# A change to a kernel

A Trainium2 kernel in raw Bass. Each change is traced through the code before it is run; then its result is given, and at the end why.

## The inputs

From the reference program:

~~~python
D_MODEL = 1024
BATCH = 1
SEQ = 512
DEPTH = 1
GRID_W = 64
CTX_LEN = 256
RET_HEADS = 8
RET_QK_DIM = 64
RET_V_DIM = 128
RET_QK_WIDTH = RET_HEADS * RET_QK_DIM
RET_V_WIDTH = RET_HEADS * RET_V_DIM
CHUNK = 128
ROPE_BASE = 10000.0
FOURIER_GROUPS = 4
FOURIER_GROUP_DIM = 128
FOURIER_WIDTH = FOURIER_GROUPS * FOURIER_GROUP_DIM
Q_OFF = 0
K_OFF = Q_OFF + RET_QK_WIDTH
V_OFF = K_OFF + RET_QK_WIDTH
G_OFF = V_OFF + RET_V_WIDTH
F_OFF = G_OFF + RET_V_WIDTH
IN_COLS = F_OFF + FOURIER_WIDTH
N_BRANCHES = 2
FFN_DIM = 2816
CONV_W = 3
N_MOD = 6
EPS = 1e-6
A_GROUPS = 8
A_WIDTH = 1024
A_GROUP_DIM = A_WIDTH // A_GROUPS
N_HEADS = 16
N_KV_HEADS = 4
HEAD_DIM = 64
B_WIDTH = N_HEADS * HEAD_DIM
KV_WIDTH = N_KV_HEADS * HEAD_DIM
WINDOW = 128
BLOCK = 128
N_EXPERTS = 16
CAPACITY_FACTOR = 2
D_EXPERT = 2048
OFF_U = 0
OFF_VA = OFF_U + A_WIDTH
OFF_Q = OFF_VA + A_WIDTH
OFF_K = OFF_Q + B_WIDTH
OFF_VB = OFF_K + KV_WIDTH
OFF_GATE = OFF_VB + KV_WIDTH
_drawn_inputs = setup_inputs
def setup_inputs(seed=0):
    out = dict(first_inputs(seed))
    for name, value in second_inputs(seed + 1).items():
        if name != "x":
            out[name + "_2"] = value
    return out
def setup_inputs(seed=0):
    import zlib
    import numpy as np
    out = dict(_drawn_inputs(seed))
    spreads = {}
    factors = {'b_mod': 4.787,
     'norm1_w': 4.223,
     'b_branch_gate': 8.0,
     'norm2_w': 3.28,
     'conv_b': 8.0,
     'ctx_2': 8.0,
     'c_ctx_2': 6.144,
     'b_ada_2': 5.752,
     'norm1_g_2': 8.0,
     'b_merge_gate_2': 8.0,
     'gmlp_ln_g_2': 8.0,
     'gmlp_ln_b_2': 8.0,
     'b_spatial_2': 8.0,
     'attn_sink_2': 8.0,
     'w_proj_b_2': 3.289,
     'norm2_g_2': 8.0}
    for name, (base, spread) in spreads.items():
        noise = np.random.default_rng([zlib.crc32(name.encode()), seed]).standard_normal(out[name].shape)
        drawn = base * np.exp(spread * noise) if base else spread * noise
        out[name] = __import__('jax').numpy.asarray(drawn.astype(out[name].dtype))
    for name, factor in factors.items():
        out[name] = (out[name] * factor).astype(out[name].dtype)
    return out
~~~

## The kernel

This version passes the check below. Parts that the changes do not touch are left out, as marked.

~~~python
from contextlib import ExitStack
import numpy as np
import concourse.bass as bass
from concourse import mybir
F32 = mybir.dt.float32
F32R = mybir.dt.float32r
ALU = mybir.AluOpType
ACT = mybir.ActivationFunctionType
AX = mybir.AxisListType
P = 128
D = 1024
KT = D // P
# ... lines 13 to 27 left out
NH, NKV, HD = 16, 4, 64
# ... lines 29 to 42 left out
for _name, _w in (("ident", 128), ("mask", 256), ("iota", 64),
# ... lines 44 to 48 left out
def window(i):
    n = i % TT
    b0, b1 = max(n - 1, 0), min(n + 2, TT)
    return i // TT, n, b0, b1, b1 - b0 + CT
def masked(n):
    return [(0, 0)] * (n > 0) + [(min(n, 1) + 1, 1)] * (n < TT - 1)
# ... lines 55 to 60 left out
def turn_bank(i, u):
    return 6 + (u + (window(i)[4] == 4)) % 2
def turns_before(i, by):
    return sum(min(window(j)[4], ACT_TURNS) if by == "A" else max(window(j)[4] - ACT_TURNS, 0)
               for j in range(i))
class Banks:
    def __init__(self):
        self.tiles, self.where, self.units = [], {}, []
    def add(self, name, by, width=1):
# ... lines 70 to 81 left out
    def before(self, name):
        _, _, u, _, w = self.tiles[self.where[name]]
        need = {}
        for v in range(u, u + w):
            for back in range(v - 8, -1, -8):
                if self.units[back] is not None:
                    _, by, _, nth, _ = self.tiles[self.units[back]]
# ... lines 89 to 91 left out
def plan_banks():
    b = Banks()
    def norm(tag):
        b.add(tag, "A")
        b.add((tag, "wide"), "D")
# ... lines 97 to 102 left out
    b.add(("n1", "wide"), "D")
# ... lines 104 to 108 left out
    for i in range(8):
        if i == 4:
            b.add(("nc", "wide"), "D")
# ... lines 112 to 151 left out
    for k in range(KT // 2):
        if k == 2:
            b.add(("n3", "wide"), "D")
        b.add(("cT2", k), "AD"[k % 2])
    for n in range(KT):
# ... lines 157 to 159 left out
        if n >= 6:
            b.add(("nf1" if n == 6 else "nc2", "wide"), "D")
# ... lines 162 to 197 left out
def build_two_blocks(nc, x, c, ctx, w_mod, w_in, ret_decay_f, ret_decay_b, w_ret_out, w_four_out,
# ... lines 199 to 204 left out
    with es:
        def sb(name, *shape):
            return es.enter_context(nc.sbuf_tensor(name, [P, *shape], F32))
# ... lines 208 to 214 left out
        xT = sb("xT", KT, L)
        cst = sb("cst", NCONST)
        mean_ones = sb("mean_ones", P + 1)
        cols = sb("cols", 4, P)
        mod_cols, mod_cols2 = sb("mod_cols", 48, 2), sb("mod_cols2", 48, 2)
        scale_a = sb("scale_a", 3, KT)
        sc_pad = sb("sc_pad", KT, 32)
        small = sb("small", 160)
        ps = es.enter_context(nc.psum_tensor("ps", [P, 8 * 512], F32))
        def const(name):
            a, b = CONST[name]
            return cst[:, a:b]
        ident = const("ident")
        eps_col = small[:, 0:1]
        def at(off, *dims, rounded=False):
            n = int(np.prod(dims))
            assert off + n <= AW, (off, n)
            v = (arena_r if rounded else arena)[:, off:off + n]
            if len(dims) == 2:
                v = v.rearrange("p (a b) -> p a b", a=dims[0])
            if len(dims) == 3:
                v = v.rearrange("p (a b c) -> p a b c", a=dims[0], b=dims[1])
            if len(dims) == 4:
                v = v.rearrange("p (a b c d) -> p a b c d", a=dims[0], b=dims[1], c=dims[2])
            return v
        def slot(i, k):
            return slots[i % SLOTS][:, :].rearrange("p (k n) -> p k n", k=k)
        names = """landed0 landed1 landed2 landed3 landed4 landed5 landed6 landed7 chunk_free tile_full freed_a freed_d consts_in
            vecs_in half_low x_squared_odd ctx_in ctx_t_in first_mods bcast_in dve_chain pool_chain ones_ready silu_ready mods_ready high_ready low_ready
            loads_turn merged_high merged_low branch_high branch_low act_high act_low h_plain
# ... lines 245 to 251 stand in the diff
            yg_ready tok_full tok_squared tok_root tok_recip out_ready rows_in mod_landed0 mod_landed1 mod_landed2""".split()
        S = {n: es.enter_context(nc.semaphore(n)) for n in names}
        FREED = {"A": S["freed_a"], "D": S["freed_d"]}
        def tile(name):
            w = banks.tiles[banks.where[name]][4]
            k = banks.bank(name)
            return ps[:, k * 512:k * 512 + 512 * w]
        filled = []
        def claim(pe, name):
            for by, count in banks.before(name):
                pe.wait_ge(FREED[by], count)
            return tile(name)
        def fill(name, last):
            assert banks.where[name] == len(filled), name
            filled.append(name)
            last.then_inc(S["tile_full"], 1)
        def wait_full(eng, name):
            eng.wait_ge(S["tile_full"], banks.where[name] + 1)
            return tile(name)
        evacuated = {"A": 0, "D": 0}
        def free(name, by, last):
            _, b, _, nth, _ = banks.tiles[banks.where[name]]
            evacuated[by] += 1
            assert b == by and nth == evacuated[by], name
            if last is None:
                nc.vector.sem_inc(FREED[by], 1)
            else:
                last.then_inc(FREED[by], 1)
        def wait_freed(eng, name):
            _, by, _, nth, _ = banks.tiles[banks.where[name]]
# ... lines 282 to 402 left out
        branch_lows = {t: [at(o, k, L, rounded=True) for o, k in v] for t, v in branches.items()}
        norm_tags = ["n1", "nc", "n2", "n3", "nf1", "nc2", "n4"]
        sq8 = at(0, KT, L)
        merged_low = {"m1": at(5120, KT, L, rounded=True), "m2": at(8192, KT, L, rounded=True)}
# ... lines 407 to 427 left out
        hc_highs = [at(0, 4, LC, rounded=True), at(9216, 4, LC, rounded=True)]
        hc_low = at(10240, KT, LC, rounded=True)
# ... lines 430 to 458 left out
        act_low_v = at(0, FT, L, rounded=True)
        act_highs = [at(14336, 4, L, rounded=True), h_high, h_low, at(11264, 2, L, rounded=True)]
        def act_high(k):
            return act_highs[(k + 4) // 8][:, k if k < 4 else (k - 4) % 8, :]
        conv = at(11264, 4, L)
        gelu_a = at(13312, 2, L)
        hc2 = at(14336, KT, LC)
        hc2_slot = high_slot(split.index(chunk_at["in2", 5]))
        hc2_high = slots_r[hc2_slot][:, 0:KT * LC].rearrange("p (k n) -> p k n", k=KT)
        hc2_low = at(14336, KT, LC, rounded=True)
        hc2_parts = (lambda k, a, b: hc2_high[:, k, a:b], lambda k, a, b: hc2_low[:, k, a:b])
        ug = at(0, KT, L)
        va = at(4096, TT, D)
        ln_rows = at(8192, 2, D)
        bs_rows = at(10240, NG, P)
        ws_t = at(11264, NG, P)
        ws_raw = at(12288, NG, P)
        mixed = at(13312, 2, L)
        stats = at(16384, TT, 16)
        q2 = at(4096, KT, L)
        kdup = at(8192, NKV, L)
        krot = at(10240, 2, L)
        rope_cs2 = at(11264, 2, L)
        raw2 = at(12288, 2, L)
        rcos2 = at(13312, 2, L)
        rsin2 = at(16384, 2, L)
        vb = at(11264, TT, NKV * HD)
        kcdup = at(10240, NKV, LC)
        vcx = at(12288, CT, NKV * HD)
        spare, spare_r = slots[high_slot(gate_split - 1)], slots_r[high_slot(gate_split - 1)]
        PW = 5 * P
# ... lines 490 to 497 stand in the diff
        wsel_ts = [at(15360 + 512 * i, L) for i in range(2)]
        xe = at(12288, KT, P)
        y_sb = at(13312, D)
        rt_work = hT[:, 0, :]
        aff_t = hT[:, 1, :]
        rank = at(16384, L)
        chosen = hT[:, 2, :]
        aff = at(17408, TT, NE)
        rt_small = at(17472, 64)
        slot_of = at(17536, TT, NE)
        top8 = at(17600, 8)
        chosen_tok = at(17664, TT, NE)
        route_bias = rt_small[:, 16:32]
        perm_cols = rt_small[:, 32:48].rearrange("p (v r j) -> p v r j", v=2, r=2)
        slot_w = rt_small[:, 48:50]
        hmid = hT[:, 0:4, :].rearrange("p a b -> p (a b)")
        hmid_t = hT[:, 4:8, :].rearrange("p a b -> p (a b)").rearrange("p (k n) -> p k n", k=16)
        def turned_at(it):
            return 4 if it == PAIRS - 1 else 0
        def weighed_at(it):
            return 6 if it == PAIRS - 1 else 0
        g2_row, final_row = at(0, D), at(D, D)
        out_sb = slots[0][:, :].rearrange("p (t d) -> p t d", t=TT)
        squared = slots[1][:, :].rearrange("p (t d) -> p t d", t=TT)
        tok_sums = small[:, 48:52]
        decay = small[:, 8:24]
        sink = small[:, 24:40]
        ea = small[:, 64:80]
        lg = small[:, 80:96]
        qcol = small[:, 96:108].rearrange("p (a b) -> p a b", a=3)
# ... lines 528 to 535 left out
        def _(sp):
# ... lines 537 to 614 left out
        def _(pe):
# ... lines 616 to 661 left out
            def turn(name, parts):
                t = claim(pe, name)
                for o, src in parts:
                    rows = src.shape[0]
                    last = pe.transpose(t[:, o:o + rows], src, ident[0:rows, 0:rows])
# ... lines 667 to 685 left out
            def spread(m, tag, width):
                pe.wait_ge(S["recip_ready"], m + 1)
                t = claim(pe, (tag, "wide"))
                for j in range(width // P):
                    last = pe.matmul(t[:, j * P:(j + 1) * P], recip[:, j:j + 1].broadcast_to([P, P]), ident,
                                     start=True, stop=True)
                fill((tag, "wide"), last)
            def mod_turn(tag, c):
                wait_freed(pe, (tag, c))
                t = claim(pe, (tag, "T", c))
                for j in range(4):
                    last = pe.matmul(t[:, 2 * j:2 * j + 2], m_sb[:, c % 2, j * P:(j + 1) * P],
                                     const("modsel"), start=True, stop=True)
# ... lines 699 to 883 left out
            norm(4, "nf1", L, lambda: feature_tiles(("in2", 1), [("u", 6)], h_parts, c0=2 * P), 6)
            feature_tiles(("in2", 1), [("u", 7)], h_parts, c0=3 * P)
            spread(5, "nc2", LC)
            for hh in range(2):
                token_tiles(("in2", 2 + hh), [("va", hh, t) for t in range(TT)], h_parts)
            pe.wait_ge(S["stage2_in"], 16 * 4)
            for i in range(2):
                turn(("ws", i), [(j * P, ws_raw[:, 4 * i + j, :]) for j in range(4)])
            feature_tiles(("in2", 4), [("q2", 0)], h_parts)
            wait_freed(pe, ("ws", 1))
            for cc in range(TT):
                pe.wait_ge(S["ln_ready"], cc + 1)
                for g in range(NG):
                    t = claim(pe, ("mix", g)) if cc == 0 else tile(("mix", g))
                    last = pe.matmul(t[:, cc * P:(cc + 1) * P], va[:, cc, g * P:(g + 1) * P], ws_t[:, g, :],
                                     start=True, stop=True)
                    if cc == TT - 1:
                        fill(("mix", g), last)
            feature_tiles(("in2", 4), [("q2", i) for i in range(1, 4)], h_parts, c0=P)
            feature_tiles(("in2", 5), [("q2", 4 + i) for i in range(4)], h_parts)
            feature_tiles(("in2", 6), [("k2", i) for i in range(2)], h_parts)
            token_tiles(("in2", 6), [("vb", t) for t in range(TT)], h_parts, c0=256, width=256)
            pe.wait_ge(S["h_ready"], 5 * KT)
            feature_tiles(("in2", 6), [("kc2", 1)], hc2_parts, width=LC, c0=P)
            feature_tiles(("in2", 6), [("kc2", 0)], hc2_parts, width=LC)
            token_tiles(("in2", 6), [("vc2", 0)], hc2_parts, c0=256, width=256)
            def att_scores(i, p):
                kv, n, b0, b1, nb = window(i)
                w = (b1 - b0) * P
                if i:
                    pe.wait_ge(S["exp_done"], 4 * (i - 1) + 2 * p + 2)
# ... lines 915 to 930 stand in the diff
                        if whole and j:
                            continue
                        if j:
                            pe.wait_ge(S["as_half"], 2 * i + p + 1)
                        k0, k1 = j * P, LC if whole else (j + 1) * P
                        last = pe.matmul(ps[:, c + w + k0:c + w + k1], q2[o:o + 64, 2 * kv + p, n * P:(n + 1) * P],
                                         kcdup[o:o + 64, kv, k0:k1], start=True, stop=True)
                        if k1 == LC:
                            last.then_inc(S["as_full"], 1)
            def att_turn(i, u):
                nb = window(i)[4]
                if u >= nb:
                    return
                pe.wait_ge(S["exp_done"], 4 * i + (4 * u + 3) // nb + 1)
                if u >= 2 and u - 2 < ACT_TURNS:
                    pe.wait_ge(S["at_kept_a"], turns_before(i, "A") + u - 1)
                elif u >= 2:
                    pe.wait_ge(S["at_kept_d"], turns_before(i, "D") + u - 1 - ACT_TURNS)
                elif u == 0 and i:
                    pe.wait_ge(S["at_kept_a"], turns_before(i, "A"))
                    pe.wait_ge(S["at_kept_d"], turns_before(i, "D"))
                if turn_bank(i, u) == 7 and u < 2 and i >= 2:
                    pe.wait_ge(S["pv_free"], i - 1)
                t = ps[:, turn_bank(i, u) * 512:(turn_bank(i, u) + 1) * 512]
                for x in range(4):
                    r, b = divmod(4 * u + x, nb)
                    last = pe.transpose(t[:, x * P:(x + 1) * P],
                                        probs2[(4 * i + r) % 6][:, b * P:(b + 1) * P], ident)
                last.then_inc(S["at_full"], 1)
            def att_values(i):
                kv, n, b0, b1, nb = window(i)
                pe.wait_ge(S["at_kept_a"], turns_before(i + 1, "A"))
                pe.wait_ge(S["at_kept_d"], turns_before(i + 1, "D"))
                if i + 1 < UNITS and turn_bank(i + 1, 3) == 7:
                    pe.wait_ge(S["at_kept_d"], turns_before(i + 1, "D") + 1)
                elif i + 1 < UNITS:
                    pe.wait_ge(S["at_kept_a"], turns_before(i + 2, "A"))
                else:
                    pe.wait_ge(S["pv_free"], i)
                t = ps[:, 7 * 512:8 * 512]
                pt = prob_ts[i % 2][:, 0:4 * nb * P].rearrange("p (a g b q) -> p g b a q", a=2, g=2, b=nb)
                for b in range(nb):
                    vals = vb[:, b0 + b, :] if b < b1 - b0 else vcx[:, b - (b1 - b0), :]
                    for g in range(2):
                        pe.matmul(t[64 * g:64 * g + 64, 0:256].rearrange("p (a q) -> p a q", a=2),
                                  vals[:, kv * HD:(kv + 1) * HD], pt[:, g, b, :, :],
                                  start=(b == 0), stop=(b == nb - 1))
                pe.wait_ge(S["r_ready"], i + 1)
                for a in range(2):
                    for g in range(2):
                        r = 2 * a + g
                        last = pe.matmul(t[64 * g:64 * g + 64, 256 + a * P:256 + (a + 1) * P],
                                         rden[:, i % 2, r:r + 1].broadcast_to([P, 64]), ident,
                                         start=True, stop=True)
                        if a == 1:
                            last.then_inc(S["pv_full"], 1)
            def first_gate(n):
# ... lines 988 to 994 stand in the diff
            for i in range(UNITS + 2):
                if i == UNITS // 2:
                    pe.wait_ge(S["kdup_ready"], 2)
                    wait_freed(pe, ("kc2", 1))
                if i < UNITS:
                    att_scores(i, 0)
                if i == 1:
                    wait_freed(pe, ("kc2", 1))
                    wait_freed(pe, ("vc2", 1))
                if i == UNITS:
                    pe.wait_ge(S["exp_done"], 4 * UNITS)
                    first_gate(0)
                if 0 < i <= UNITS:
                    att_turn(i - 1, 0)
                    att_turn(i - 1, 1)
                if i < UNITS:
                    att_scores(i, 1)
                if i == 0:
                    token_tiles(("in2", 6), [("vc2", 1)], hc2_parts, c0=256, width=256, t0=1)
                if 0 < i <= UNITS:
                    for u in range(2, 5):
                        att_turn(i - 1, u)
                if i == UNITS + 1:
                    first_gate(1)
                if i >= 2:
                    att_values(i - 2)
            first_gate(2)
            pe.wait_ge(S["pv_free"], UNITS)
            merge("m2")
            out_proj("out2", "m2", 6, "n4")
# ... lines 1025 to 1033 left out
            for t in range(TT):
                last = pe.transpose(a[0:NE, t * P:(t + 1) * P], aff[:, t, :], ident)
# ... lines 1036 to 1041 left out
            for r in range(2):
                for g in range(2):
                    for i, src in enumerate((scale_a[:, 2, g:KT:2], mod_cols2[:, 24 + g:24 + KT:2, 0])):
                        last = pe.matmul(v[64 * g:64 * g + 64, i, r, :], ident[:, r:P:2], src, start=True, stop=True)
# ... lines 1046 to 1048 left out
            for t in range(TT):
                last = pe.transpose(a[:, t * NE:(t + 1) * NE], chosen[0:NE, t * P:(t + 1) * P], ident[0:NE, 0:NE])
# ... lines 1051 to 1053 left out
            for t in range(TT):
                last = pe.transpose(a[:, t * NE:(t + 1) * NE], rank[0:NE, t * P:(t + 1) * P], ident[0:NE, 0:NE])
            fill("slotT", last)
            def expert_chunk(it, m, rows):
                sl = m % ESLOTS
                loads = sum(queued_parts(n) for n in range(sl, NCH, RAW)) if sl < RAW else int(sl in [i for i, _ in early.values()])
# ... lines 1060 to 1062 left out
            def bank(b, n=1):
                return ps[:, b * 512:(b + n) * 512]
# ... lines 1065 to 1077 left out
            def widen(it, j, first, full):
# ... lines 1079 to 1085 left out
                b0 = 0 if first == 0 else 4
                for r in range(2):
                    start, stop = j + r == 0, j == STEPS - 1 and r == 1
                    for n in range(FQ):
                        la = pe.matmul(bank(b0 + n)[0:64, :], xe[:, 2 * j + r, 0:64],
                                       wa[:, r, n * 512:(n + 1) * 512], start=start, stop=stop)
                        lb = pe.matmul(bank(b0 + n)[64:128, :], xe[:, 2 * j + r, 64:128],
# ... lines 1093 to 1102 left out
            def scatter(it, b0):
                pe.wait_ge(S["y_ready"], 2 * it + 2)
                for d in range(KT):
                    if d >= 4:
                        pe.wait_ge(S["x_added"], KT * it + d - 3)
                    pe.matmul(bank(b0 + d % 4), y_sb[:, d * P:(d + 1) * P], wsel_ts[it % 2],
                              start=True, stop=True).then_inc(S["sc_full"], 1)
            def weigh(it):
                b0 = weighed_at(it)
                pe.wait_ge(S["hmt_ready"], FQ * it + (FQ if b0 else 2))
                if it == 0:
                    pe.wait_ge(S["rank_masked"], 1)
                for t in range(TT):
                    pe.matmul(bank(b0 + 1)[:, 0:2], sels[it % 2][:, t, :], aff[:, t, 2 * it:2 * it + 2],
                              start=(t == 0), stop=(t == TT - 1))
                for e in range(2):
                    pe.matmul(bank(b0)[64 * e:64 * e + 64, :],
                              ident[0:NE, 2 * it + e:2 * it + e + 1].broadcast_to([NE, 64]),
                              rank[0:NE, :], start=True, stop=True).then_inc(S["wsel_full"], 1)
            def turn_hidden(it, n):
                pe.wait_ge(S["hm_ready"], FQ * it + n + 1)
                for r in range(4):
                    last = pe.transpose(bank(n + turned_at(it))[:, r * P:(r + 1) * P],
                                        hmid[:, n * 512 + r:(n + 1) * 512:4], ident)
                last.then_inc(S["hmt_full"], 1)
            def spread_rows(it):
                pe.wait_ge(S["x_added"], KT * it)
                for i, src in enumerate((mod_cols2[:, 40:48, 0], cols[:, 3, V1["final"]:V1["final"] + KT])):
                    for k in range(KT):
                        last = pe.matmul(bank(4 + 2 * i, 2)[:, k * P:(k + 1) * P],
                                         src[:, k:k + 1].broadcast_to([P, P]), ident, start=True, stop=True)
                    last.then_inc(S["rows_full"], 1)
            def turn_rest(t):
                for k in range(KT):
                    pe.matmul(bank(TOKEN_BANKS[t], 2)[:, k * P:(k + 1) * P], xT[:, k, t * P:(t + 1) * P], ident,
# ... lines 1138 to 1199 left out
        def _(act_e):
            A = act_e.activation
            def copy_out(name, dst, func=ACT.Copy, width=512, **kw_):
# ... lines 1203 to 1241 left out
            def round_h(nth, k, high, src):
                act_e.wait_ge(S["h_plain"], KT * nth + k + 1)
                A(high(k, 0, src.shape[2]), src[:, k, :], ACT.Copy).then_inc(S["h_rounded"], 1)
            issued = [0]
            def prepare(name):
                for i in next_splits(issued, name):
# ... lines 1248 to 1253 left out
                    A(slots_r[high_slot(i)][:, 0:n], slots[sl][:, 0:n], ACT.Copy).then_inc(S["high_ready"], 1)
# ... lines 1255 to 1258 left out
            def half_high(kind, i, q):
# ... lines 1260 to 1263 left out
                c = slice(q * SLOT // 2, (q + 1) * SLOT // 2)
                A(slots_r[high_slot(at_split)][:, c], slots[split[at_split] % RAW][:, c], ACT.Copy).then_inc(
# ... lines 1266 to 1279 left out
            def rope_raw(tag, i, g, rawbuf, scale):
# ... lines 1281 to 1283 left out
                copy_out((tag, i), rawbuf[i] if g < 8 else rawbuf[:, i % 2, :], ACT.Copy, scale=scale)
            def branch_highs(tag, p, ks):
                for k in ks:
                    A((h_high, h_low)[p][:, k, :], branch_views[tag][p][:, k, :], ACT.Copy).then_inc(
                        S["branch_high"], 1)
            def merge_gates(tag, vi):
                for i, (kind, part, nq) in enumerate(MERGE):
# ... lines 1291 to 1314 left out
                    if i == 7:
                        wait_full(act_e, (tag, "proj", "a", 1, 3))
                        for k in range(KT):
                            act_e.wait_ge(S["merged_ready"], (0 if tag == "m1" else KT) + k + 1)
                            A(h_high[:, k, :], merge_views[tag][0][:, k, :], ACT.Copy).then_inc(S["merged_high"], 1)
# ... lines 1320 to 1382 left out
            def g_high(q):
# ... lines 1384 to 1389 left out
                c = slice(q * SLOT // 4, (q + 1) * SLOT // 4)
                A(slots_r[high_slot(g_split)][:, c], slots[split[g_split] % RAW][:, c], ACT.Copy).then_inc(
                    S["g_quarter"], 1)
            def keep_head(j, g):
# ... lines 1394 to 1397 left out
                free(("o", j, g), "A", A(obuf[:, 2 * j + g, :], t, ACT.Copy))
# ... lines 1399 to 1460 left out
            def round_act(k):
                act_e.wait_ge(S["act_ready"], k + 1 if k < FT - 2 else FT)
                A(act_high(k), act[:, k, :], ACT.Copy).then_inc(S["act_high"], 1)
# ... lines 1464 to 1485 left out
            def first_high(q):
# ... lines 1487 to 1489 left out
                c = slice(q * SLOT // 4, (q + 1) * SLOT // 4)
                A(slots_r[high_slot(first_in2)][:, c], slots[split[first_in2] % RAW][:, c], ACT.Copy).then_inc(
# ... lines 1492 to 1511 left out
            half_high("in2", 1, 0)
            half_high("in2", 1, 1)
            issued[0] = first_in2 + 2
            square_tiles(4, xT, L)
            for n in range(KT):
                if n % 4 == 0:
                    prepare(("in2", n // 4))
                if n == 6:
                    norm_root(4, "nf1", L)
                if n == 7:
                    act_e.wait_ge(S["ctx_squared"], 1)
                    token_root(5, ctx_sums, CT)
                copy_out(("u", n), ug[:, n, :], ACT.Gelu_apprx_tanh)
            norm_affine(5, hc2, LC, lambda k: scale_a[:, 1, k:k + 1], lambda k: mod_cols2[:, k, 1:2])
            for hh in range(2):
                prepare(("in2", 2 + hh))
                for t in range(TT):
                    copy_out(("va", hh, t), va[:, t, hh * 512:(hh + 1) * 512], ACT.Gelu_apprx_tanh)
                    if hh:
                        act_e.wait_ge(S["ln_stats"], t + 1)
                        A(stats[:, t, 14:15], stats[:, t, 13:14], ACT.Sqrt, bias=eps_col).then_inc(S["ln_root"], 1)
            for i in range(2):
                copy_out(("ws", i), ws_t[:, 4 * i:4 * i + 4, :].rearrange("p a b -> p (a b)"))
            for i in range(8):
                if i == 4:
                    prepare(("in2", 5))
                rope_raw("q2", i, 8 + i, raw2, HD ** -0.5)
                if i == 0:
                    prepare(("in2", 4))
            wait_full(act_e, last_tile["in2", 5])
            for k in range(KT):
# ... lines 1543 to 1550 stand in the diff
            act_e.wait_ge(S["kdup_ready"], 1)
            t = wait_full(act_e, ("kc2", 0))
            for kv in range(2):
                for o in (0, 64):
                    last = A(kcdup[o:o + 64, kv, :], t[64 * kv:64 * kv + 64, 0:LC], ACT.Copy)
            free(("kc2", 0), "A", last)
            copy_out(("vc2", 0), vcx[:, 0, :], width=256)
            def att_exp(i, p):
                kv, n, _, _, nb = window(i)
                act_e.wait_ge(S["nm_ready"], 2 * i + p + 1)
                for g in range(2):
                    r = 2 * p + g
                    c = 3 * 512 * p + g * nb * P
                    j = 4 * i + r
                    if j >= 6:
                        before, rb = divmod(j - 6, 4)
                        nbb = window(before)[4]
                        upto = (rb * nbb + nbb - 1) // 4 + 1
                        act_e.wait_ge(S["at_full"], sum(window(x)[4] for x in range(before)) + upto)
                    if i >= 2:
                        act_e.wait_ge(S["r_ready"], i - 1)
                    A(probs2[j % 6][:, 0:nb * P], ps[:, c:c + nb * P], ACT.Exp,
                      bias=neg_m[:, i % 2, r:r + 1], accum_out=den[:, i % 2, r:r + 1]).then_inc(S["exp_done"], 1)
            def att_sink(i):
                act_e.wait_ge(S["sink_arg"], i + 1)
                act_e.wait_ge(S["exp_done"], 4 * i + 4)
                A(sink_e[:, i % 2, :], sink_t[:, i % 2, :], ACT.Exp).then_inc(S["sink_exp"], 1)
            def att_keep(i, u):
                act_e.wait_ge(S["at_full"], sum(window(x)[4] for x in range(i)) + u + 1)
                A(prob_ts[i % 2][:, 512 * u:512 * u + 512], ps[:, turn_bank(i, u) * 512:(turn_bank(i, u) + 1) * 512],
                  ACT.Copy).then_inc(S["at_kept_a"], 1)
            def gate_high(q):
# ... lines 1583 to 1586 left out
                c = slice(q * SLOT // 4, (q + 1) * SLOT // 4)
                last = A(slots_r[high_slot(gate_split)][:, c], slots[split[gate_split] % RAW][:, c], ACT.Copy)
# ... lines 1589 to 1617 left out
            free("affT", "A", A(aff_t[0:NE, :], wait_full(act_e, "affT")[0:NE, :], ACT.Copy))
# ... lines 1619 to 1624 left out
            def keep_gathered(it):
                for d in range(4):
# ... lines 1627 to 1631 left out
                    last = A(xe[:, d, :], ps[:, 6 * 512 + d * P:6 * 512 + (d + 1) * P], ACT.Identity,
# ... lines 1633 to 1637 left out
            for it in range(PAIRS):
                free_before = LOOP_FREE + it * PAIR_CHUNKS
                if it == PAIRS - 1:
                    for i, dst in enumerate((g2_row, final_row)):
                        act_e.wait_ge(S["rows_full"], i + 1)
                        for hh in range(2):
                            A(dst[:, hh * 512:(hh + 1) * 512], ps[:, (4 + 2 * i + hh) * 512:(5 + 2 * i + hh) * 512],
                              ACT.Copy).then_inc(S["rows_kept"], 1)
                for n in range(FQ):
# ... lines 1647 to 1650 left out
                    A(hmid[:, n * 512:(n + 1) * 512], ps[:, n * 512:(n + 1) * 512], ACT.Silu).then_inc(
                        S["silu_done"], 1)
                for n in range(FQ):
                    act_e.wait_ge(S["hmt_full"], FQ * it + n + 1)
                    A(hmid_t[:, 4 * n:4 * n + 4, :].rearrange("p a b -> p (a b)"),
                      ps[:, (turned_at(it) + n) * 512:(turned_at(it) + n + 1) * 512], ACT.Copy).then_inc(
                          S["hmt_ready"], 1)
                if it + 1 < PAIRS:
                    keep_gathered(it + 1)
                    act_e.wait_ge(S["chunk_free"], free_before + PAIR_CHUNKS)
                    for hh in range(2):
                        A(y_sb[:, hh * 512:(hh + 1) * 512], ps[:, (4 + hh) * 512:(5 + hh) * 512],
                          ACT.Copy).then_inc(S["y_ready"], 1)
            A(small[:, 4:5], eps_col, ACT.Sqrt)
            for t in range(TT):
                act_e.wait_ge(S["tok_full"], 2 * t + 2)
                b = TOKEN_BANKS[t]
                A(squared[:, t, :], ps[:, b * 512:(b + 2) * 512], ACT.Square,
# ... lines 1669 to 1673 left out
        def _(ve):
            chained = [0]
            def link(ins):
                chained[0] += 1
                ins.then_inc(S["dve_chain"], 1)
                ve.wait_ge(S["dve_chain"], chained[0])
            def wide(v, *shape):
                return v.broadcast_to(list(shape))
# ... lines 1682 to 1689 left out
            def half_low(kind, i, q):
                at_split = split.index(chunk_at[kind, i])
                ve.wait_ge(S["quarter_high"], QUARTERS[kind, i] + q + 1)
                c = slice(q * SLOT // 2, (q + 1) * SLOT // 2)
# ... lines 1694 to 1717 left out
            def mod_columns(tag, c):
                cc, vi = (mod_cols, 0) if tag == "mod1" else (mod_cols2, 3)
                b = cols[:, vi, V1["b_mod"] + 4 * c:V1["b_mod"] + 4 * c + 4]
                if (tag, c) in ROW_MODS:
# ... lines 1722 to 1724 left out
                    link(ve.tensor_tensor(v, v, wide(b.unsqueeze(2), P, 4, n), ALU.add))
# ... lines 1726 to 1729 left out
                free((tag, "T", c), "D", ve.tensor_tensor(v, t, wide(b.unsqueeze(3), P, 2, 2, 2), ALU.add))
# ... lines 1731 to 1737 left out
            def mod_scales(tag, which):
                cc, vi = (mod_cols, 0) if tag == "mod1" else (mod_cols2, 3)
                for i in which:
# ... lines 1741 to 1743 left out
                    if tag == "mod2" and i == 0:
                        link(last)
# ... lines 1746 to 1748 left out
            def norm_recip(m, tag, width):
# ... lines 1750 to 1754 left out
                if m:
                    wait_full(ve, (norm_tags[m - 1], "wide"))
                ve.reciprocal(recip[:, 0:n], root[:, 0:n]).then_inc(S["recip_ready"], 1)
            def norm_scale(m, tag, src, dst, width, weight=None, split_h=None):
                r = wait_full(ve, (tag, "wide"))[:, 0:width]
# ... lines 1760 to 1771 left out
                free((tag, "wide"), "D", None)
            def rope_halves(tag, i, g, cs, rawbuf, rsinbuf, rcosbuf, dst):
# ... lines 1774 to 1781 left out
                link(last)
                ve.wait_ge(S["rope_cos"], g + 1)
                ve.tensor_tensor(dst, rsinbuf[:, i % 2, :], rcosbuf[:, i % 2, :], ALU.add).then_inc(S["q_ready"], 1)
            def centred(name, dst):
                t = wait_full(ve, name).rearrange("p (h e) -> p h e", e=DV)
                link(ve.tensor_reduce(negmean[:, 0:4], t, AX.X, ALU.add))
                link(ve.tensor_scalar(negmean[:, 4:8], negmean[:, 0:4], -1.0 / DV, None, ALU.mult))
                free(name, "D", ve.tensor_tensor(dst.rearrange("p (h e) -> p h e", e=DV), t,
                                                 wide(negmean[:, 4:8].unsqueeze(2), P, 4, DV), ALU.add))
# ... lines 1791 to 1832 left out
            def projected(tag, cc):
                prepare((tag, 0))
                if tag == "out2":
                    ve.wait_ge(S["router_in"], 16)
                    ve.tensor_tensor(sc_pad[:, :, NE:2 * NE], sc_pad[:, :, 0:NE],
                                     wide(scale_a[:, 2, :].unsqueeze(2), P, KT, NE), ALU.mult).then_inc(
# ... lines 1839 to 1864 left out
            def first_low(q):
                c = slice(q * SLOT // 2, (q + 1) * SLOT // 2)
# ... lines 1867 to 1896 left out
            link(last)
# ... lines 1898 to 1904 left out
            for d in range(2):
                for t in range(CT):
                    ve.tensor_tensor(kw[:, d, t, :].rearrange("p (h e) -> p h e", e=DK),
                                     kc[:, t, :].rearrange("p (h e) -> p h e", e=DK),
                                     wide(ctxw[:, d, t, :].unsqueeze(2), P, H1, DK), ALU.mult).then_inc(
# ... lines 1910 to 1922 left out
                        free("S", "D", ve.tensor_copy(state[:, :, :, :].rearrange("p d j e -> p (d j e)"), ss))
            def finish_head(j, g):
                wait_freed(ve, ("var", j, g))
                link(ve.reciprocal(rinvs[j][g], rinvs[j][g]))
# ... lines 1927 to 1942 left out
            for q in range(4):
                ve.wait_ge(S["g_quarter"], q + 1)
                c = slice(q * SLOT // 4, (q + 1) * SLOT // 4)
# ... lines 1946 to 1995 left out
            for j in range(UPN):
                for n in range(4):
# ... lines 1998 to 2000 left out
                    link(ve.scalar_tensor_tensor(conv[:, n, 1:L], t[:, 0:L - 1], cols[:, 1, f:f + 1],
# ... lines 2002 to 2026 left out
            for n in range(KT):
                residual([("down", n)], 40, mod_cols, n)
                for q in {0: (0,), KT - 1: (1, 2, 3)}.get(n, ()):
                    ve.wait_ge(S["quarter_high"], QUARTERS["in2", 0] + q + 1)
                    c = slice(q * SLOT // 4, (q + 1) * SLOT // 4)
# ... lines 2032 to 2057 left out
            for t in range(TT):
# ... lines 2059 to 2061 left out
                link(last)
                ve.bn_aggr(stats[:, t, 12:14], stats[:, t, 0:12]).then_inc(S["ln_stats"], 1)
                ve.wait_ge(S["ln_stats"], t + 1)
                link(ve.tensor_scalar(stats[:, t, 15:16], stats[:, t, 12:13], -1.0, None, ALU.mult))
                link(ve.scalar_tensor_tensor(va[:, t, :], va[:, t, :], stats[:, t, 15:16], ln_rows[:, 0, :],
                                             ALU.add, ALU.mult))
                ve.wait_ge(S["ln_root"], t + 1)
                link(ve.reciprocal(stats[:, t, 14:15], stats[:, t, 14:15]))
                ve.scalar_tensor_tensor(va[:, t, :], va[:, t, :], stats[:, t, 14:15], ln_rows[:, 1, :],
                                        ALU.mult, ALU.add).then_inc(S["ln_ready"], 1)
            for g in range(NG):
                t = wait_full(ve, ("mix", g)).rearrange("p (c q) -> p c q", q=P)
                if g >= 2:
                    ve.wait_ge(S["ya_ready"], g - 1)
                free(("mix", g), "D", ve.tensor_tensor(
                    mixed[:, g % 2, :].rearrange("p (c q) -> p c q", q=P), t,
                    wide(bs_rows[:, g, :].unsqueeze(1), P, TT, P), ALU.add))
            ve.wait_ge(S["ya_ready"], NG)
            for i in range(8):
                if i % 4 == 0:
                    prepare(("in2", 4 + i // 4))
                rope_halves("q2", i, 8 + i, rope_cs2, raw2, rsin2, rcos2, q2[:, i, :])
            for k in range(KT):
                low_h(4, k, *hc2_parts, hc2)
            for i in range(2):
                rope_halves("k2", i, 16 + i, rope_cs2, raw2, rsin2, rcos2, krot[:, i, :])
            ve.wait_ge(S["q_ready"], 18)
            for kv in range(NKV):
                for o in (0, 64):
                    last = ve.tensor_copy(kdup[o:o + 64, kv, :],
                                          krot[64 * (kv % 2):64 * (kv % 2) + 64, kv // 2, :])
                if kv % 2:
# ... lines 2094 to 2102 stand in the diff
                    ve.wait_ge(S["sink_exp"], i - 1)
                ve.scalar_tensor_tensor(neg_m[:, i % 2, 2 * p:2 * p + 2], tops[:, p, :], -1.0, nsink[:, h:h + 2],
                                        ALU.mult, ALU.min).then_inc(S["nm_ready"], 1)
                if p:
                    ve.wait_ge(S["nm_ready"], 2 * i + 2)
                    ve.tensor_tensor(sink_t[:, i % 2, :], neg_m[:, i % 2, :], sink[:, 4 * kv:4 * kv + 4],
                                     ALU.add).then_inc(S["sink_arg"], 1)
            def att_recip(i):
                ve.wait_ge(S["sink_exp"], i + 1)
                if i >= 2:
                    ve.wait_ge(S["pv_full"], 2 * (i - 1))
                link(ve.tensor_tensor(rden[:, i % 2, :], den[:, i % 2, :], sink_e[:, i % 2, :], ALU.add))
                ve.reciprocal(rden[:, i % 2, :], rden[:, i % 2, :]).then_inc(S["r_ready"], 1)
            def att_keep(i, u):
                if u >= window(i)[4]:
                    return
                ve.wait_ge(S["at_full"], sum(window(x)[4] for x in range(i)) + u + 1)
                ve.tensor_copy(prob_ts[i % 2][:, 512 * u:512 * u + 512],
                               ps[:, turn_bank(i, u) * 512:(turn_bank(i, u) + 1) * 512]).then_inc(S["at_kept_d"], 1)
            def att_out(i):
                kv, n = window(i)[:2]
                t = ps[:, 7 * 512:8 * 512].rearrange("p (m a q) -> p m a q", m=2, a=2)
                v = q2[:, 2 * kv:2 * kv + 2, n * P:(n + 1) * P]
                ve.wait_ge(S["pv_full"], 2 * (i + 1))
                link(ve.tensor_copy(v, t[:, 0, :, :]))
                ve.tensor_tensor(v, v, t[:, 1, :, :], ALU.mult).then_inc(S["pv_free"], 1)
            def gate_low(q):
                sl = split[gate_split] % RAW
                ve.wait_ge(S["high_ready"], gate_split + 1)
                c = slice(q * SLOT // 4, (q + 1) * SLOT // 4)
                last = ve.tensor_tensor(slots_r[sl][:, c], slots[sl][:, c],
# ... lines 2134 to 2136 left out
            def late_context_keys():
                ve.wait_ge(S["kdup_ready"], 2)
                t = wait_full(ve, ("kc2", 1))
                for kv in (2, 3):
                    for o in (0, 64):
                        last = ve.tensor_copy(kcdup[o:o + 64, kv, :], t[64 * (kv % 2):64 * (kv % 2) + 64, 0:LC])
# ... lines 2143 to 2164 left out
            wait_full(ve, ("nc2", "wide"))
# ... lines 2166 to 2169 left out
            free("router", "D", ve.tensor_tensor(aff, r, wide(recip[:, 0:TT].unsqueeze(2), P, TT, NE), ALU.mult))
            wait_freed(ve, "router")
            link(ve.tensor_tensor(aff, aff, wide(route_bias.unsqueeze(1), P, TT, NE), ALU.add))
            link(ve.tensor_reduce(top, aff, AX.X, ALU.max))
            ve.tensor_tensor(aff, aff, wide(top.unsqueeze(2), P, TT, NE), ALU.subtract).then_inc(
                S["row_ready"], 1)
            ve.wait_ge(S["aff_exp"], 1)
            link(ve.tensor_reduce(rt_small[:, 4:8], aff, AX.X, ALU.add))
            link(ve.reciprocal(rt_small[:, 4:8], rt_small[:, 4:8]))
            ve.tensor_tensor(aff, aff, wide(rt_small[:, 4:8].unsqueeze(2), P, TT, NE), ALU.mult).then_inc(
                S["aff_ready"], 1)
            src = wait_full(ve, "affT")[0:NE, :]
            for i in range(CAP // 8):
                link(ve.max(top8[0:NE, :], src))
# ... lines 2184 to 2188 left out
                else:
                    link(ins)
# ... lines 2191 to 2202 left out
            def select(it):
                if it >= 2:
                    ve.wait_ge(S["wsel_full"], 2 * (it - 1))
                for e in range(2):
                    last = ve.tensor_tensor(sels[it % 2][:, :, 64 * e:64 * e + 64],
                                            wide(const("iota").unsqueeze(1), P, TT, CAP),
                                            wide(slot_of[:, :, 2 * it + e].unsqueeze(2), P, TT, CAP), ALU.is_equal)
                last.then_inc(S["sel_ready"], 1)
            def keep_gathered(it):
# ... lines 2212 to 2214 left out
                for d in range(4, 8):
                    j, r = divmod(d, 2)
                    last = ve.tensor_scalar(xe[:, d, :], ps[:, 6 * 512 + d * P:6 * 512 + (d + 1) * P],
# ... lines 2218 to 2220 left out
            def weighed(it):
# ... lines 2222 to 2224 left out
                b0 = weighed_at(it)
                ve.tensor_copy(slot_w[0:64, 0:1], bank(b0 + 1)[0:64, 0:1])
                link(ve.tensor_copy(slot_w[64:128, 0:1], bank(b0 + 1)[64:128, 1:2]))
                ve.tensor_scalar(wsel_ts[it % 2], bank(b0), const("slotcol"), slot_w[:, 0:1],
                                 ALU.is_equal, ALU.mult).then_inc(S["wsel_ready"], 1)
            def bank(b):
                return ps[:, b * 512:(b + 1) * 512]
# ... lines 2232 to 2235 left out
            def add_scattered(it, b0):
                for d in range(KT):
                    ve.wait_ge(S["sc_full"], KT * it + d + 1)
                    b = b0 + d % 4
                    ve.scalar_tensor_tensor(xT[:, d, :], ps[:, b * 512:(b + 1) * 512],
                                            mod_cols2[:, 40 + d, 0:1], xT[:, d, :],
                                            ALU.mult, ALU.add).then_inc(S["x_added"], 1)
            for it in range(PAIRS):
# ... lines 2244 to 2247 left out
                for n in range(FQ):
# ... lines 2249 to 2253 left out
                    ve.tensor_tensor(hmid[:, n * 512:(n + 1) * 512], hmid[:, n * 512:(n + 1) * 512],
                                     ps[:, (4 + n) * 512:(5 + n) * 512], ALU.mult).then_inc(S["hm_ready"], 1)
# ... lines 2256 to 2263 left out
            for t in range(TT):
# ... lines 2265 to 2267 left out
                for hh in range(2):
                    c = slice(hh * 512, (hh + 1) * 512)
# ... lines 2270 to 2272 left out
        def _(po):
# ... lines 2274 to 2307 left out
            def table_diagonal(h):
                po.wait_ge(S["table_exp"], h + 1)
                tb = tables[h // 2 % 2][h % 2][:, 384:512]
                po.tensor_tensor(tb, tb, ident, ALU.add).then_inc(S["table_ready"], 1)
# ... lines 2312 to 2379 left out
def shape_constants():
# ... lines 2381 to 2386 left out
    put("ident", p == n)
    mask = np.zeros((P, 2, P), f)
    mask[:, 0] = np.where(n >= p, 0.0, -1e30)
    mask[:, 1] = np.where(n <= p, 0.0, -1e30)
    put("mask", mask.reshape(P, 2 * P))
# ... lines 2392 to 2438 left out
    for i, rows, at in ((0, first, V1), (1, dict(w0=conv[0], w1=conv[1]), V2),
                        (2, dict(w2=conv[2], b=w["conv_b"]), V3), (3, second, V4)):
# ... lines 2441 to 2478 left out
~~~

## The check

Each version is built for the chip and then run in the instruction-level simulator with its race detector on. The run must end, and the outputs must be finite and agree with the reference within bounds. A version can fail by a data race, a semaphore race, a deadlock, NaN or inf, wrong values, a read of memory that it has not written, or a refusal by the build. The simulator fills memory that was never written with NaN and refuses most reads of bytes that still belong to an earlier tile.

## Change 1, to the kernel above

~~~diff
--- before.py
+++ after.py
@@ -245,7 +245,7 @@
             h_rounded h4_ready sq_ready sum_ready quarter_high final_ready root_ready ctx_squared x_squared g_quarter recip_ready scaled h_ready rope_cos rope_in q_ready kw_ready
             decay_ready qdec_ready dist_in table_in table_arg table_exp table_ready o_square g_ready
             merged_ready conv_mid gelu_ready act_ready ln_ready ln_stats ln_root ya_ready exp_done
-            kdup_ready mask_ready as_half as_full nm_ready sink_arg sink_exp at_full at_kept_a at_kept_d
+            kdup_ready as_half as_full nm_ready sink_arg sink_exp at_full at_kept_a at_kept_d
             r_ready pv_full pv_free row_ready aff_exp router_in router_w aff_ready rank_ready sel_ready wsel_full
             wsel_ready xe_full xe_low xe_high gate_full up_full silu_done hm_ready hmt_full hmt_ready y_ready sc_full x_added
             f_ready stored decay_exp stage2_in mod_summed half_free xe_first xe_first_kept aff_read chosen_ready rank_masked last0 last1 last2 last3 late0 late1 late2 rows_full rows_kept
@@ -490,8 +490,7 @@
         probs2 = [at(15360 + PW * j, PW) for j in (2, 3, 0, 1)] + [spare[:, 4 * PW + PW * j:5 * PW + PW * j]
                                                                for j in range(2)]
         prob_ts = [at(12800, 4 * PW), spare[:, 0:4 * PW]]
-        mask_r = at(18048, 2, P, rounded=True)
-        ident_r = at(17920, P, rounded=True)
+        mask = const("mask").rearrange("p (m s) -> p m s", m=2)
         h2_tok = at(0, TT, D)
         eslots = [*slots, at(4096, SLOT), at(8192, SLOT)]
         sels = [at(14336 + 512 * i, TT, P) for i in range(2)]
@@ -915,16 +914,8 @@
                 heads = [(64 * g, 3 * 512 * p + g * nb * P) for g in range(2)]
                 for o, c in heads:
                     local = pe.matmul(ps[:, c:c + w], q2[o:o + 64, 2 * kv + p, n * P:(n + 1) * P],
-                                      kdup[o:o + 64, kv, b0 * P:b1 * P], start=True, stop=False)
+                                      kdup[o:o + 64, kv, b0 * P:b1 * P], start=True, stop=True)
                 local.then_inc(S["as_half"], 1)
-                for o, c in heads:
-                    if len(masked(n)) == 2:
-                        t = ps[:, c:c + w].rearrange("p (b s) -> p b s", s=P)[:, 0:3:2, :]
-                        pe.matmul(t, ident_r, mask_r, start=False, stop=True)
-                    else:
-                        (b, m), = masked(n)
-                        pe.matmul(ps[:, c + b * P:c + b * P + P], ident_r, mask_r[:, m, :],
-                                  start=False, stop=True)
                 for j in range(2):
                     for o, c in heads:
                         whole = (c + w) // 512 == (c + w + P) // 512
@@ -988,7 +979,6 @@
                 name = ("m2", *MERGE[0])
                 feature_tiles(name, [(*name, n)], h_parts, c0=n * P)
             pe.wait_ge(S["kdup_ready"], 1)
-            pe.wait_ge(S["mask_ready"], 2)
             wait_freed(pe, ("vb", 2))
             wait_freed(pe, ("kc2", 0))
             wait_freed(pe, ("vc2", 0))
@@ -1543,8 +1533,6 @@
                 round_h(4, k, hc2_parts[0], hc2)
             for i in range(2):
                 rope_raw("k2", i, 16 + i, raw2, 1.0)
-            A(ident_r, ident, ACT.Copy).then_inc(S["mask_ready"], 1)
-            A(mask_r, const("mask").rearrange("p (m s) -> p m s", m=2), ACT.Copy).then_inc(S["mask_ready"], 1)
             act_e.wait_ge(S["q_ready"], 18)
             for t in range(TT):
                 copy_out(("vb", t), vb[:, t, :], width=256)
@@ -2094,9 +2082,12 @@
                     last.then_inc(S["kdup_ready"], 1)
             link(ve.tensor_scalar(nsink, sink, -1.0, None, ALU.mult))
             def att_max(i, p):
-                kv, _, _, _, nb = window(i)
+                kv, n, _, _, nb = window(i)
                 c, h = 3 * 512 * p, 4 * kv + 2 * p
                 ve.wait_ge(S["as_full"], 4 * i + 2 * p + 2)
+                blocks, ms = slice(masked(n)[0][0], masked(n)[-1][0] + 1, 2), slice(masked(n)[0][1], masked(n)[-1][1] + 1)
+                t = ps[:, c:c + 2 * nb * P].rearrange("p (g b s) -> p g b s", g=2, s=P)[:, :, blocks, :]
+                link(ve.tensor_tensor(t, t, wide(mask[:, ms, :].unsqueeze(1), P, 2, len(masked(n)), P), ALU.add))
                 link(ve.tensor_reduce(tops[:, p, :],
                                       ps[:, c:c + 2 * nb * P].rearrange("p (g s) -> p g s", g=2), AX.X, ALU.max))
                 if i >= 2:
~~~

### Trace

1. The hunks in order.
   - The semaphore `mask_ready` leaves the name list.
   - `mask_r` (arena 18048 to 18304) and `ident_r` (17920 to 18048) go. `mask`, a [P, 2, P] view of the constants in `cst`, comes in.
   - In `att_scores` the local score matmul gets `stop=True`, and the mask matmuls into banks 0, 1, 3 and 4 go.
   - Before the attention loop PE loses `wait_ge(S["mask_ready"], 2)`.
   - ACT loses the two copies that filled `ident_r` and `mask_r`.
   - In `att_max` DVE adds the mask in place in PSUM, under `link`, before the row maximum.

2. The shapes of the windows. TT is 4 and CT is 2. For n=0, `b0, b1` = 0, 2 and nb=4. For n=1 they are 0, 3 and nb=5. For n=2 they are 1, 4 and nb=5. For n=3 they are 2, 4 and nb=4. `masked(n)` gives [(1,1)] for n=0, [(0,0),(2,1)] for n=1 and n=2, and [(0,0)] for n=3.

3. Do the new slices choose the same blocks?
   - n=0: `blocks` = slice(1,2,2), which is block 1, and `ms` = slice(1,2), which is mask 1.
   - n=1 and n=2: slice(0,3,2), blocks 0 and 2, with `ms` = slice(0,2).
   - n=3: slice(0,1,2), block 0, with `ms` = slice(0,1).

   These are the blocks and masks of the removed matmuls. `t` has shape [P, 2, len, P], and the mask is [P, len, P], then [P, 1, len, P], then widened to [P, 2, len, P]. Both heads get it, and the shapes agree.

4. Is the orientation the same? The removed matmul computed `ident_r.T @ mask_r`, which puts mask[p, s] on partition p, column s. The scores have the query on the partition, since `q2` is stationary, and the key on the column. The direct addition puts mask[p, s] in the same place. Adding 0 leaves a score unchanged, and adding -1e30 makes its exponential zero, so the values hold.

5. Is the new operand legal? Input `t` is in PSUM and the mask is in SBUF. The Trainium skill's PSUM page allows VectorE one PSUM tensor input and 4-byte writes; both are met with F32. There are three free dimensions, as in the `mod_columns` addition with `wide(b.unsqueeze(3), P, 2, 2, 2)`. The columns run from c to c + 1280 at most, so 0 to 1280 or 1536 to 2816, the range that the reduction reads. Only one tensor input is in SBUF, so the rule on quadrants has nothing to act on.

6. Does DVE see finished scores? `ve.wait_ge(S["as_full"], 4 * i + 2 * p + 2)` counts one increment per head. At i=0, p=0 it asks for 2, at i=5, p=1 for 24, and at i=15, p=1 for 64. A `whole` head increments at j=0 and a split head at j=1. The local matmuls come before those on PE, and the Trainium skill's TensorE page says matmuls complete in program order.

7. With the full-array mask matmuls gone, can two row tiles write one bank together? Heads use rows 0 to 63 and 64 to 127.
   - nb=4, p=0: head 0 writes 0:256 and 256:512 in bank 0; head 1 writes 512:768 and 768:1024 in bank 1. No bank is shared.
   - nb=5, p=0: head 0 writes 0:384 and 384:512 in bank 0. Head 1 writes 640:1024 in bank 1, then 1024:1280 in bank 2. Head 0 at j=1 writes 512:640, which is bank 1, shared with head 1's local matmul.

   Before that write stands `pe.wait_ge(S["as_half"], 2 * i + p + 1)`. `local` is head 1's matmul after the loop, so the count is raised by exactly the competing writer. p=1 repeats this in banks 3 to 5. The wait closes the hazard without the mask matmuls.

8. Can `start=True` of a context matmul now destroy a local partial sum? It clears bits, not data, and no later matmul adds to either part. With `stop=True` on the local matmul each group is closed by itself.

9. Is the DVE write ordered with its readers? `link` makes DVE wait on `dve_chain` for the addition before `tensor_reduce`, and that is linked too. `nm_ready` follows, and ACT waits `nm_ready` at 2i + p + 1 before it reads with Exp. The same-engine hazard is covered, and so is the one between engines.

10. Can PE or ACT touch the bank during the DVE write? PE reaches the next use of these banks only after `exp_done` ≥ 4(i-1) + 2p + 2, meaning both Exps of the preceding unit in this half. Those Exps wait for `nm_ready`, hence for the DVE addition. ACT's Exp for (i, 0) works in banks 0 to 2 while DVE does (i, 1) in banks 3 to 5. Turns and values stay in banks 6 and 7.

11. Who writes `cst` before DVE reads it? It is loaded as constants, and PE has used `ident` from it in matmuls whose fills DVE waited for. PE's own constant wait is in lines left out. The chain through `as_full` puts this read after ACT and PE work that used the constants. No printed line writes `cst` later.

12. What did the lost `mask_ready` wait also order? It said ACT had passed `round_h` for hc2 and the k2 copies. PE still waits `kdup_ready` ≥ 1, which follows `q_ready` 18, and `wait_freed` of ("kc2", 0) and ("vc2", 0). The ("kc2", 0) free is attached to an ACT instruction behind the removed ones in ACT's order, so the remaining waits imply more than the old one. No printed line waits for `mask_ready` any more, and the removed arena bytes have no printed reader left.

13. Weighing: no step found a fault. The riskiest new access is the in-place DVE write over banks that PE fills and ACT reads. It is closed by `as_full`, `link`, `nm_ready` and `exp_done`. The row-tile sharing of bank 1 is closed by `as_half`. The forecast is a pass, with the remaining doubt in the unseen constant and plan lines.

Verdict before the run: it passes the check (chance of passing: 90 in 100).

### Result

The version passed the check. It also gave the right result on a Trainium2 chip.

## Why change 1 passed

A near version failed with a data race:

~~~text
PsumBankConflict: PSUM bank conflict (core 0): DVE READ(ps) and the earlier PE WRITE(ps) both use PSUM bank 0, partitions 0-31, and nothing orders them: the earlier instruction is PE instruction #4407 and engine DVE is only synchronized with PE instructions through #4406.
Prior Instruction I-5486 :  PE Matmult out=[dt.float32@ps_set+256:[[4096, 128], [1, 256]]] in=[dt.float32@arena_set+10240:[[18432, 64], [1, 256]], dt.float32@arena_set+4096:[[18432, 64], [1, 128]]] start_tensor_calc=True stop_tensor_calc=True tile_size=(64, 128) tile_position=(0, 0)  update:S[as_full]++1
[cut]
~~~

From that version to this one:

~~~diff
--- before.py
+++ after.py
@@ -2085,9 +2085,8 @@
                 kv, n, _, _, nb = window(i)
                 c, h = 3 * 512 * p, 4 * kv + 2 * p
-                ve.wait_ge(S["as_half"], 2 * i + p + 1)
+                ve.wait_ge(S["as_full"], 4 * i + 2 * p + 2)
                 blocks, ms = slice(masked(n)[0][0], masked(n)[-1][0] + 1, 2), slice(masked(n)[0][1], masked(n)[-1][1] + 1)
                 t = ps[:, c:c + 2 * nb * P].rearrange("p (g b s) -> p g b s", g=2, s=P)[:, :, blocks, :]
                 link(ve.tensor_tensor(t, t, wide(mask[:, ms, :].unsqueeze(1), P, 2, len(masked(n)), P), ALU.add))
-                ve.wait_ge(S["as_full"], 4 * i + 2 * p + 2)
                 link(ve.tensor_reduce(tops[:, p, :],
                                       ps[:, c:c + 2 * nb * P].rearrange("p (g s) -> p g s", g=2), AX.X, ALU.max))
~~~

The easiest place to break is the new in-place add in `att_max`. DVE now writes, as well as reads, score banks that PE also fills with context scores. `ve.wait_ge(S["as_full"], 4 * i + 2 * p + 2)` stands before the add and asks for the last context matmul of both heads. `as_half` comes from head 1's local matmul, before any context matmul of that half.

The near version waited for `as_half` before the add and for `as_full` only before the reduction. Its message names PE #4407, a 64-row matmul writing columns 256 to 512 of `ps` from arena 10240 (`kcdup`) with `update:S[as_full]++1`. That is head 0's whole context matmul at i=0, p=0. DVE was synchronized only through #4406, likely head 1's local matmul. The DVE instruction is not printed; likely it is the add, whose head 0 part is columns 128 to 256.

The columns are disjoint, yet both lie in bank 0. The message gives the rule as a bank conflict. The Trainium skill's PSUM page says the same of the chip: disjoint columns of one bank and quadrant still collide.

After the add, `link`, `nm_ready` and `exp_done` order the reduction, ACT's Exp and PE's reuse. Where head 0's split context write shares bank 1 with head 1's local one, PE's own `as_half` wait separates the row tiles.

The trace in hindsight. Step 6 decided the case: the `as_full` counts 2, 24 and 64 recount correctly, and the near version shows what falls without that wait. Step 7's banks, step 9's chain and step 10's reuse also recount. Step 11 leaned on left-out lines for PE's wait on the constants; the simulator pass settles that doubt for its race detector, and the chip run gave the right result. The near version on a chip: not run.

To carry over. When a PSUM update moves from the PE to DVE, check that its wait covers every PE write to the same bank and quadrant, not only the columns the update touches.
